# A change to a kernel

A Trainium2 kernel in raw Bass. Each change is traced through the code before it is run; then its result is given, and at the end why.

## The inputs

From the reference program:

~~~python
D_MODEL = 1024
BATCH = 1
SEQ = 512
DEPTH = 1
GRID_W = 64
CTX_LEN = 256
N_MIXERS = 4
N_MOD = 6
EPS = 1e-6
FFN_HIDDEN = -(-8 * D_MODEL // (3 * 256)) * 256
GLA_HEADS = 4
GLA_QK = D_MODEL // 2
GLA_VD = D_MODEL
GLA_DK = GLA_QK // GLA_HEADS
GLA_DV = GLA_VD // GLA_HEADS
GLA_RANK = 16
GLA_GATE_NORM = 16.0
GLA_CHUNK = 64
GLA_IN = 2 * GLA_QK + GLA_VD + D_MODEL + 2 * GLA_RANK
HY_SHORT = 3
HY_BANDS = 16
HY_EMB = 1 + 2 * HY_BANDS
HY_FILTER_DIM = 64
HY_DECAY_TARGET = 1e-2
HY_FAST_DECAY = 0.3
HY_SLOW_DECAY = 1.5
ML_HEADS = 4
ML_INNER = 2 * D_MODEL
ML_DH = ML_INNER // ML_HEADS
ML_BLOCK = 4
ML_NBLOCKS = ML_INNER // ML_BLOCK
ML_CONV = 3
ML_CHUNK = 64
S5_GROUP = 16
S5_GROUPS = D_MODEL // S5_GROUP
S5_STATE = 64
S5_DT_MIN = 1e-3
S5_DT_MAX = 1e-1
N_GLA = (DEPTH + 3) // N_MIXERS
N_HY = (DEPTH + 2) // N_MIXERS
N_ML = (DEPTH + 1) // N_MIXERS
N_S5 = DEPTH // N_MIXERS
MIX_WIDTH = D_MODEL
POOL_WIDTH = MIX_WIDTH // 2
POOL_WINDOWS = (2, 4, 8, 16)
RET_HEADS = 4
def setup_inputs(seed=0):
    out = dict(first_inputs(seed))
    for name, value in second_inputs(seed + 1).items():
        if name != "x":
            out[name + "_2"] = value
    return out
def setup_inputs(seed=0):
    import zlib
    import numpy as np
    out = dict(_drawn_inputs(seed))
    spreads = {}
    factors = {'gla_norm_g': 5.065,
     'ffn1_norm_2': 3.046,
     'pool_scale_2': 2.761,
     'ret_norm_2': 4.333,
     'ffn2_norm_2': 3.824}
    for name, (base, spread) in spreads.items():
        noise = np.random.default_rng([zlib.crc32(name.encode()), seed]).standard_normal(out[name].shape)
        drawn = base * np.exp(spread * noise) if base else spread * noise
        out[name] = jnp.asarray(drawn.astype(out[name].dtype))
    for name, factor in factors.items():
        out[name] = (out[name] * factor).astype(out[name].dtype)
    return out
~~~

## The kernel

This version passes the check below. Parts that the changes do not touch are left out, as marked.

~~~python
from contextlib import ExitStack, contextmanager
import numpy as np
import concourse.bass as bass
from concourse import mybir
ALU = mybir.AluOpType
ACT = mybir.ActivationFunctionType
F32 = mybir.dt.float32
F32R = mybir.dt.float32r
U32 = mybir.dt.uint32
P = 128
D = 1024
T = 512
TC = 256
KD = D // P
# ... lines 15 to 17 left out
CPU = UC // P
UNIT = KD * UC
EPS = 1e-6
# ... lines 21 to 28 left out
PAIRS = T // P
HR = 4
RCH = T // P
# ... lines 32 to 35 left out
for _name, _w in (("c", 2 * KD), ("mod_b", 6 * KD), ("norm_g", 4 * KD), ("b_gate", 2 * HG), ("gla_g", 2),
                  ("ffn1_g", KD), ("mix_g", KD), ("pool_scale", 4), ("ret_g", 4), ("ffn2_g", KD),
                  ("final_g", KD)):
    COLS[_name] = _n
    _n += _w
# ... lines 41 to 46 stand in the diff
    def __init__(self, eng):
        self.eng, self.n, self.i, self.per = eng, {}, None, {}
    def expect(self, sem, more=1):
        self.n[sem] = self.n.get(sem, 0) + more
    def has(self, sem):
        return self.n.get(sem, 0) > 0
    def now(self, sem, back=0):
        value = self.n.get(sem, 0) - back
        assert value > 0, str(sem)
        if self.i is not None and self.per.get(sem, 0):
            value = self.i * self.per[sem] + value
        return value
    def next(self, sem, more=1):
        self.expect(sem, more)
        return self.now(sem)
    def upto(self, sem, value):
        self.n[sem] = max(value, self.n.get(sem, 0))
        return self.now(sem)
    @contextmanager
    def loop(self, turns, per):
        start = dict(self.n)
        with self.eng.Fori(0, turns) as i:
            self.i, self.per = i, per
            yield i
            self.i = None
        for sem, n in self.n.items():
            grown = n - start.get(sem, 0)
            assert grown == per.get(sem, 0), (str(sem), grown, per.get(sem, 0))
            self.n[sem] = start.get(sem, 0) + turns * grown
        self.per = {}
def build(nc, a):
    with ExitStack() as ctx:
# ... lines 79 to 95 left out
        KB = 1024
        base = nc.sbuf_base
# ... lines 98 to 107 left out
        a_hi = place("a_hi", [P, KD, T], F32R, act_at)
        a_lo = place("a_lo", [P, KD, T], F32R, act_at + 16 * KB)
# ... lines 110 to 142 left out
        m_hi = place("m_hi", [P, KD, T], F32R, big)
        m_lo = place("m_lo", [P, KD, T], F32R, big + 16 * KB)
# ... lines 145 to 147 left out
        gr = place("gr", [P, HR, T], F32, big + 56 * KB)
# ... lines 149 to 155 left out
        ret_sq_t = [place(f"ret_sq_t{s}", [P, T], F32, big + (64 + 2 * s) * KB) for s in range(2)]
        tmp = [place(f"tmp{s}", [P, T]) for s in range(4)]
        col4 = place("col4", [P, 16])
        root4 = place("root4", [P, 16])
# ... lines 160 to 176 left out
        ident = place("ident", [P, P])
# ... lines 178 to 182 left out
        roots = place("roots", [P, T], F32, reset_at)
        bank = [ctx.enter_context(nc.psum_tensor(f"bank{b}", [P, T], F32)) for b in range(8)]
        ready = [sem(f"bank_ready{b}") for b in range(8)]
        free = [sem(f"bank_free{b}") for b in range(8)]
        raw_loaded = [sem(f"raw_loaded{s}") for s in range(2)]
        hi_done = [sem(f"weight_hi_done{s}") for s in range(2)]
        lo_done = [sem(f"weight_lo_done{s}") for s in range(2)]
        unit_used = [sem(f"unit_used{s}") for s in range(2)]
# ... lines 191 to 206 left out
        var_done, root_done, diag_done = sem("mean_square_done"), sem("inverse_root_done"), sem("diagonal_done")
        y_squared, sum_step = sem("y_squared"), sem("square_sum_step")
        y_scaled, x_added = sem("y_scaled"), sem("x_added")
        scaled, norm_hi, norm_lo = sem("norm_scaled"), sem("norm_hi_done"), sem("norm_lo_done")
        silu_done, prod_done, gate_hi, gated = sem("silu_done"), sem("product_done"), sem("gated_hi_done"), sem("gated_done")
        chunk_done, sq_done = sem("chunk_done"), sem("chunk_squared")
        pair_out = [sem(f"column_pair_out{j}") for j in range(2)]
        gate_scaled, up_scaled = sem("gate_scaled"), sem("up_scaled")
        roots_spread, roots_copied = sem("norm_roots_spread"), sem("norm_roots_copied")
        pool_step, ret_sums_done = sem("pool_step"), sem("retention_sums_done")
        pool_squared, gate_out = sem("pool_squared"), sem("retention_gate_scaled")
# ... lines 218 to 229 left out
        u_copied, pooled, mixed_hi, mixed_lo = sem("pool_input_copied"), sem("pooled_done"), sem("mixed_hi_done"), sem("mixed_lo_done")
        roped, ret_in, ret_scores = sem("rotated"), sem("retention_operand_done"), sem("retention_scores_done")
        ktok_done, r_state, v_copied = sem("key_turned"), sem("retention_state_done"), sem("v_copied")
        gate_silu, ret_sq = sem("gate_silu_done"), sem("retention_squared")
        sums_ready, roots_ready = sem("square_sums_ready"), sem("roots_spread")
# ... lines 235 to 238 left out
        silu_in, up_ready, out_ready = sem("ffn_gate_ready"), sem("ffn_up_ready"), sem("ffn_out_ready")
        proj_ready, pool_mapped, mix_out = sem("projection_ready"), sem("pool_mapped"), sem("mix_out_ready")
# ... lines 241 to 244 left out
        def col(name, j=0, n=1):
            return cols[:, COLS[name] + j:COLS[name] + j + n]
# ... lines 247 to 252 left out
        def _(sp):
# ... lines 254 to 294 left out
            def ffn(w_in, w_out):
                both = {x[s]: 1 for x in (hi_done, lo_done) for s in range(2)}
                for n in range(3):
                    load(n % 2, w_in[n])
                with cnt.loop(F // UC - 2, both) as i:
                    for n in (3, 4):
                        load(n % 2, w_in[bass.ds(i * 2 + n, 1)].rearrange("u p w -> p (u w)"))
                load(1, w_in[2 * F // UC - 1])
                with cnt.loop(D // UC, {x: 2 for x in both}) as i:
                    for j, (k0, k1) in enumerate(OUT_PARTS):
                        src = w_out[bass.ds(i, 1), :, k0 * UC:k1 * UC].rearrange("u p w -> p (u w)")
                        load(j % 2, src, (k1 - k0) * UC)
# ... lines 307 to 391 left out
        def _(pe):
            cnt = Counts(pe)
            filled = [False] * 8
# ... lines 395 to 398 left out
            def mm(out, lhs, rhs, first, last):
                return pe.matmul(out, lhs, rhs, start=first, stop=last, skip_group_check=True)
            def mm3(out, lhs, rhs, first, last):
                mm(out, lhs[0], rhs[0], first, False)
                mm(out, lhs[0], rhs[1], False, False)
                return mm(out, lhs[1], rhs[0], False, last)
            def weights(s, k, c):
                return w_hi[s][:, k, c * P:(c + 1) * P], w_lo[s][:, k, c * P:(c + 1) * P]
            def mod_map(g):
                pe.wait_ge(mod_used, 2 * g + 2)
                for j in range(4):
                    m = mm(bank[7][:, 4 * g + j:4 * g + j + 1], mod_sum[g % 2][:, j * P:(j + 1) * P], ones[:, 0:1], True, True)
                m.then_inc(mod_mapped, 1)
            def unit(s, banks, acts, by_chunk=None, says=None, roots_to=None):
                pe.wait_ge(lo_done[s], cnt.next(lo_done[s]))
                for b in banks:
                    take(b)
                order = [(k, c) for k in range(KD) for c in range(CPU)] if by_chunk else \
                        [(k, c) for c in range(CPU) for k in range(KD)]
# ... lines 418 to 428 stand in the diff
                    if roots_to is not None and order.index((k, c)) == KD - 1:
                        broadcast(roots_to, T, tmp[3], roots_spread)
            def token_sums(b, col0, src, n, first, last):
                for j in range(n // P):
                    m = mm(bank[b][:, col0 + j:col0 + j + 1], src[:, j * P:(j + 1) * P], ones[:, 0:1], first and j == 0, last)
                return m
            def broadcast(b, n, diag, says=roots_ready):
                pe.wait_ge(diag_done, cnt.next(diag_done))
                mm(bank[b][:, 0:n], ones[:], diag[:, 0:n], True, True).then_inc(says, 1)
            def stats_summed(b):
                token_sums(b, 0, sq_sum, T, True, True).then_inc(sums_ready, 1)
# ... lines 440 to 685 left out
            def term_sums(n):
                pe.wait_ge(y_terms, 14 * n + 13)
                token_sums(6, 0, dec_k[0], T, True, True).then_inc(sums_ready, 1)
                pe.wait_ge(y_terms, 14 * n + 14)
                token_sums(5, 0, dec_k[1], T, True, True)
                pe.wait_ge(sum_step, cnt.next(sum_step, KD))
                token_sums(5, PAIRS, dec_k[2], T, True, True).then_inc(sums_ready, 1)
                spread_roots(7, 0)
            def first_pair(roots_at=None):
                pe.wait_ge(lo_done[0], cnt.next(lo_done[0]))
                for u, k in PAIR_ORDER:
                    if (u, k) == (1, 0):
                        pe.wait_ge(lo_done[1], cnt.next(lo_done[1]))
                    if u == 0:
                        pe.wait_ge(norm_lo, cnt.next(norm_lo))
                    for c in range(CPU):
                        m = mm3(bank[2 * u + c][:], weights(u, k, c), (a_hi[:, k], a_lo[:, k]), k == 0, k == KD - 1)
                        if k == KD - 1:
                            m.then_inc((silu_in, up_ready)[u], 1)
                    if (u, k) == roots_at:
                        spread_roots(4, 2 * PAIRS, roots_spread)
# ... lines 707 to 713 stand in the diff
                        pe.wait_ge(gate_free, cnt.now(gate_free))
                    if first and pair:
                        if cnt.has(up_free):
                            pe.wait_ge(up_free, cnt.now(up_free))
                        first_pair((0, 5) if scaled else None)
                        cnt.expect(gate_free, CPU)
                        cnt.expect(up_free, CPU)
                        if scaled:
                            cnt.expect(gated, CPU)
                        return
                    unit(0, (0, 1), (a_hi, a_lo), norm_lo if first else None, silu_in)
                    cnt.expect(gate_free, CPU)
                    if first and scaled:
                        pe.wait_ge(sum_step, cnt.next(sum_step, KD))
# ... lines 728 to 733 stand in the diff
                        cnt.expect(gated, CPU)
                    filled[0] = filled[1] = filled[2] = filled[3] = False
                def out_body():
                    for j in range(2):
                        pe.wait_ge(pair_out[j], cnt.now(pair_out[j]))
                        for q, (k0, k1) in enumerate(OUT_PARTS):
                            s = q % 2
                            pe.wait_ge(lo_done[s], cnt.next(lo_done[s]))
                            if k1 == KF:
                                pe.wait_ge(gated, cnt.now(gated))
                            for c in range(CPU):
                                b = 4 + 2 * j + c
                                for k in range(k0, k1):
                                    m = mm3(bank[b][:], weights(s, k - k0, c), (g_hi[:, k], g_lo[:, k]), k == 0, k == KF - 1)
                                if k1 == KF:
                                    m.then_inc(out_ready, 1)
                            if k1 < KF:
                                m.then_inc(unit_used[s], 1)
                        cnt.expect(pair_out[j])
# ... lines 753 to 764 left out
            def x_summed():
                pe.wait_ge(sum_step, cnt.next(sum_step, KD))
                stats_summed(6)
# ... lines 768 to 796 left out
            def pool_map(g):
                pe.wait_ge(pooled, cnt.next(pooled))
                if g:
                    pe.wait_ge(mixed_lo, cnt.upto(mixed_lo, g))
                mm(bank[6][:], pool_w[:, g], pool_u[g][:], True, True).then_inc(pool_mapped, 1)
            def ret_scores_of(h):
                pe.wait_ge(ret_in, cnt.next(ret_in, 2))
                if h:
                    pe.wait_ge(ret_scores, cnt.upto(ret_scores, h))
                for t in range(RCH):
                    s = slice(t * P, (t + 1) * P)
                    m = mm(bank[4][:, s], kr[:, h, s], qr[:, h, s], True, True)
                m.then_inc(ret_scored, 1)
                if h:
                    pe.wait_ge(ktok_done, cnt.upto(ktok_done, h))
                for t in range(RCH):
                    m = pe.transpose(bank[5][:, t * P:(t + 1) * P], ret_k[h % 2][:, t * P:(t + 1) * P], ident[:])
                m.then_inc(ret_keys, 1)
            def ret_states_of(h):
                pe.wait_ge(ktok_done, cnt.upto(ktok_done, h + 1))
                if h:
                    pe.wait_ge(r_state, cnt.upto(r_state, 3 * h))
                for t in range(RCH - 1):
                    m = mm(bank[7][:, t * P:(t + 1) * P], ret_kt[h % 2][:, t * P:(t + 1) * P], vr[:, t, h * P:(h + 1) * P], True, True)
                m.then_inc(ret_kv, 1)
            def ret_out_of(h):
                b = h % 2
                if h >= 2:
                    pe.wait_ge(ret_o, cnt.upto(ret_o, h - 1))
                pe.wait_ge(ret_scores, cnt.upto(ret_scores, h + 1))
                for t in range(RCH):
                    s = slice(t * P, (t + 1) * P)
                    mm(bank[b][:, s], vr[:, t, h * P:(h + 1) * P], ret_p[h % 2][:, s], t == 0, False)
                for t in range(1, RCH):
                    s = slice(t * P, (t + 1) * P)
                    pe.wait_ge(r_state, cnt.upto(r_state, 3 * h + t))
                    m = mm(bank[b][:, s], rstate[:, h % 2, t - 1], ret_q[h % 2][:, s], False, t == RCH - 1)
# ... lines 834 to 880 stand in the diff
        def _(act):
            cnt = Counts(act)
            def split_hi(s):
                act.wait_ge(raw_loaded[s], cnt.next(raw_loaded[s], 16))
                nc.scalar.activation(flat(w_hi[s]), flat(w_raw[s]), ACT.Copy).then_inc(hi_done[s], 1)
            def stream_squares(src, n, chunks, pair=0):
                for m in chunks:
# ... lines 888 to 891 left out
                    nc.scalar.activation(tmp[pair + m % 2][:, 0:n], src[:, m], ACT.Square).then_inc(sq_streamed, 1)
                if KD - 1 in chunks:
                    cnt.expect(streamed_sum, 2)
            def norm_his(dst, n, shift=None, chunks=range(KD)):
                for m in chunks:
                    act.wait_ge(scaled, cnt.next(scaled))
# ... lines 898 to 1051 left out
            def y_parts(n, m, b, done):
# ... lines 1053 to 1056 left out
                nc.scalar.activation((tmp[0] if m else dec_k[0])[:], bank[b][:], ACT.Square).then_inc(done, 1)
                act.wait_ge(y_gained, KD * n + m + 1)
                if m >= 2:
                    act.wait_ge(sum_step, KD * n + m)
                nc.scalar.activation((tmp[2] if m else dec_k[2])[:], y[:, m], ACT.Square).then_inc(y_squared, 1)
            for n in range(4):
                for c in range(CPU):
                    m = CPU * n + c
                    b = (2, 3, 0, 1)[m % 4]
                    act.wait_ge(ready[b], cnt.next(ready[b]))
# ... lines 1067 to 1081 stand in the diff
                    if first and pair:
                        act.wait_ge(silu_in, CPU if not scaled else cnt.next(silu_in, CPU))
                        split_hi(0)
                    elif first and scaled:
                        act.wait_ge(silu_in, cnt.next(silu_in, CPU))
                        split_hi(0)
                        copy_roots(5)
                    if not scaled and cnt.has(gated):
                        act.wait_ge(gated, cnt.now(gated))
                    for c in range(CPU):
                        if scaled:
                            act.wait_ge(gate_scaled, cnt.next(gate_scaled))
                            nc.scalar.activation(tmp[c][:], tmp[c][:], ACT.Silu).then_inc(silu_done, 1)
                        else:
                            act.wait_ge(silu_in, cnt.next(silu_in))
                            nc.scalar.activation(tmp[c][:], bank[c][:], ACT.Silu).then_inc(silu_done, 1)
                    if not (first and (scaled or pair)):
                        split_hi(0)
                    act.wait_ge(up_ready, cnt.next(up_ready, CPU))
                    if not scaled:
                        cnt.expect(gated, CPU)
# ... lines 1103 to 1108 stand in the diff
                        split_hi(1)
                        if not (final and j == 1):
                            act.wait_ge(unit_used[0], cnt.next(unit_used[0]))
                            split_hi(0)
                            if scaled:
                                act.wait_ge(out_ready, cnt.next(out_ready, CPU))
                            else:
                                for c in range(CPU):
                                    act.wait_ge(out_ready, cnt.next(out_ready))
                                    y_parts(1, 4 * i + 2 * j + c, 4 + 2 * j + c, pair_out[j] if c else chunk_done)
                group(True)
                with cnt.loop(F // UC - 1, {raw_loaded[0]: 16, raw_loaded[1]: 16, up_ready: CPU,
                                            **({gate_scaled: CPU} if scaled else {silu_in: CPU, gated: CPU})}):
                    group()
# ... lines 1123 to 1135 stand in the diff
            ffn(scaled=False, pair=True)
            split_hi(1)
            for m in range(KD):
                act.wait_ge(x_added, KD + m + 1)
# ... lines 1140 to 1150 stand in the diff
            copy_roots(6)
            act.wait_ge(proj_ready, cnt.next(proj_ready, CPU))
            split_hi(1)
            for n in range(2, 6):
                act.wait_ge(proj_ready, cnt.next(proj_ready, CPU))
                split_hi(n % 2)
            for n in range(2):
                for b in (2 * n, 2 * n + 1):
                    act.wait_ge(ready[b], cnt.next(ready[b]))
                    for j in range(2):
                        t = 2 * (b % 2) + j
                        nc.scalar.activation(vr[:, t, n * UC:(n + 1) * UC], bank[b][:, j * UC:(j + 1) * UC], ACT.Copy,
                                             scale=root4[:, t:t + 1]).then_inc(v_copied, 1)
                split_hi(n)
            def pool_upper(g):
                act.wait_ge(pool_mapped, cnt.next(pool_mapped))
                nc.scalar.activation(m_hi[:, g], bank[6][:], ACT.Copy, scale=col("pool_scale", g)).then_inc(mixed_hi, 1)
# ... lines 1168 to 1195 stand in the diff
                act.wait_ge(scaled, cnt.next(scaled))
                nc.scalar.activation(m_hi[:, 4 + h], gr[:, h], ACT.Copy).then_inc(mixed_hi, 1)
            for n in range(4):
# ... lines 1199 to 1205 stand in the diff
        @block.vector
        def _(dve):
            cnt = Counts(dve)
            V = nc.vector
            def split_lo(s):
                dve.wait_ge(hi_done[s], cnt.next(hi_done[s]))
                V.tensor_tensor(flat(w_lo[s]), flat(w_raw[s]), flat(w_hi[s]).bitcast(F32), ALU.subtract).then_inc(lo_done[s], 1)
# ... lines 1213 to 1231 left out
            def mean_square(b, n, width):
                dve.wait_ge(sums_ready, cnt.next(sums_ready))
                V.tensor_scalar(col4[:, 0:n], bank[b][:, 0:n], 1.0 / width, EPS, ALU.mult, ALU.add).then_inc(var_done, 1)
            def diagonal(dst, n, c0=0):
                V.tensor_tensor(dst[:, 0:n * P].rearrange("p (t q) -> p t q", q=P), spread(ident[:], 1, [P, n, P]),
                                spread(root4[:, c0:c0 + n], 2, [P, n, P]), ALU.mult).then_inc(diag_done, 1)
# ... lines 1238 to 1387 left out
            def block_factors():
# ... lines 1389 to 1391 left out
                for d in range(2):
                    to, frm = (slice(1, PAIRS), slice(0, PAIRS - 1))[::1 if d == 0 else -1]
                    first = 0 if d == 0 else PAIRS - 1
# ... lines 1395 to 1575 left out
            def x_lower(m, gains):
                dve.wait_ge(norm_hi, cnt.next(norm_hi))
                V.scalar_tensor_tensor(a_lo[:, m], xT[:, m], gains(m), a_hi[:, m].bitcast(F32),
                                       ALU.mult, ALU.subtract).then_inc(norm_lo, 1)
                cnt.expect(norm_lo)
# ... lines 1581 to 1586 left out
            def sum_pair(banks, chunks, half, to_x, j, squares):
# ... lines 1588 to 1591 left out
                for c in range(CPU):
                    out = pair_out[j] if c else chunk_done
                    if half:
                        dve.wait_ge(out_ready, cnt.next(out_ready))
                    else:
                        dve.wait_ge(mix_out, cnt.next(mix_out))
# ... lines 1598 to 1600 left out
                    else:
                        V.scalar_tensor_tensor(at[c], b, 0.5 if half else 1.0, at[c], ALU.mult, ALU.add).then_inc(out, 1)
                    cnt.expect(out)
                    if squares:
                        dve.wait_ge(out, cnt.now(out))
                        dve.wait_ge(sum_step, cnt.now(sum_step))
                        V.tensor_tensor(tmp[c][:], at[c], at[c], ALU.mult).then_inc(sq_done, 1)
# ... lines 1608 to 1614 stand in the diff
                        if scaled:
                            dve.wait_ge(roots_copied, cnt.next(roots_copied))
                    else:
                        split_lo(1)
                    if first and scaled and not pair:
                        x_roots(5)
                    if scaled:
                        for c in range(CPU):
# ... lines 1623 to 1625 left out
                            V.tensor_tensor(tmp[c][:], bank[c][:], roots[:], ALU.mult).then_inc(gate_scaled, 1)
                    if not (first and (scaled or pair)):
                        split_lo(0)
                    for c in range(CPU):
                        dve.wait_ge(up_ready, cnt.next(up_ready))
                        if scaled:
                            V.tensor_tensor(tmp[2 + c][:], bank[2 + c][:], roots[:], ALU.mult).then_inc(up_scaled, 1)
                            cnt.expect(up_scaled)
                        else:
# ... lines 1635 to 1638 left out
                            V.tensor_tensor(tmp[2 + c][:], tmp[c][:], bank[2 + c][:], ALU.mult).then_inc(prod_done, 1)
                            cnt.expect(prod_done)
                            V.tensor_tensor(hidden(g_hi, m0, c), tmp[c][:], bank[2 + c][:], ALU.mult).then_inc(gate_hi, 1)
                            cnt.expect(gate_hi)
                    if scaled:
                        for c in range(CPU):
                            dve.wait_ge(silu_done, cnt.next(silu_done))
                            dve.wait_ge(up_scaled, cnt.now(up_scaled, 1 - c))
                            V.tensor_tensor(tmp[2 + c][:], tmp[2 + c][:], tmp[c][:], ALU.mult).then_inc(prod_done, 1)
                            cnt.expect(prod_done)
                        for c in range(CPU):
                            dve.wait_ge(prod_done, cnt.now(prod_done, 1 - c))
                            V.tensor_scalar(hidden(g_hi, m0, c), tmp[2 + c][:], 1.0, None, ALU.mult).then_inc(gate_hi, 1)
                            cnt.expect(gate_hi)
                    for c in range(CPU):
                        dve.wait_ge(prod_done, cnt.now(prod_done, 1 - c))
                        dve.wait_ge(gate_hi, cnt.now(gate_hi, 1 - c))
                        V.tensor_tensor(hidden(g_lo, m0, c), tmp[2 + c][:], hidden(g_hi, m0, c).bitcast(F32), ALU.subtract).then_inc(gated, 1)
                        cnt.expect(gated)
# ... lines 1658 to 1663 stand in the diff
                            split_lo(0)
                        if not to_x:
                            for c in range(CPU):
                                cnt.expect(out_ready)
                                done = pair_out[j] if c else chunk_done
                                cnt.expect(done)
# ... lines 1670 to 1676 stand in the diff
                        return t[:, m0 + c]
                    return t[:, bass.ds(m0 * CPU + (CPU + c), 1)].rearrange("p o t -> p (o t)")
                group(0, True)
                for j in range(2):
                    V.memset(sq_sum[:, j * (T // 2):(j + 1) * (T // 2)], 0.0).then_inc(pair_out[j], 1)
                    cnt.expect(pair_out[j])
                with cnt.loop(F // UC - 1, {hi_done[0]: 1, hi_done[1]: 1, up_ready: CPU, silu_done: CPU,
                                            prod_done: CPU, gate_hi: CPU, gated: CPU, silu_in: CPU,
                                            **({up_scaled: CPU} if scaled else {})}) as i:
                    group(i)
                dve.wait_ge(gated, cnt.now(gated))
# ... lines 1688 to 1701 stand in the diff
                if m < KD:
                    y_by_root(1, m)
# ... lines 1704 to 1711 stand in the diff
            def pool_input(n):
                for c in range(CPU):
                    b = CPU * n + c
                    dve.wait_ge(proj_ready, cnt.next(proj_ready))
                    V.tensor_tensor(pool_u[b][:], bank[b][:], roots[:], ALU.mult).then_inc(u_copied, 1)
            def rotate(n):
                dst = kr if n < 4 else qr
                for c in range(CPU):
# ... lines 1720 to 1722 left out
                    dve.wait_ge(proj_ready, cnt.next(proj_ready))
# ... lines 1724 to 1729 left out
                    V.tensor_tensor(dst[:, h], dst[:, h], t[:], ALU.add).then_inc(roped, 1)
# ... lines 1731 to 1747 left out
            def ret_inputs(h):
                for out, x, r in ((ret_q[h % 2], qr, 0), (ret_k[h % 2], kr, 1)):
                    V.tensor_tensor(out[:].rearrange("p (t q) -> p t q", q=P), x[:, h].rearrange("p (t q) -> p t q", q=P),
                                    spread(decay[:, r, h], 1, [P, RCH, P]), ALU.mult).then_inc(ret_in, 1)
            def ret_decayed_scores(h):
                dve.wait_ge(ret_scored, cnt.next(ret_scored))
                V.tensor_tensor(ret_p[h % 2][:].rearrange("p (t q) -> p t q", q=P), bank[4][:].rearrange("p (t q) -> p t q", q=P),
                                spread(decay[:, 2, h], 1, [P, RCH, P]), ALU.mult).then_inc(ret_scores, 1)
            def ret_state(h):
                whole = float((1.0 - 2.0 ** (-5.0 - h)) ** P)
                dve.wait_ge(ret_kv, cnt.next(ret_kv))
                r = rstate[:, h % 2]
                V.tensor_scalar(r[:, 0], bank[7][:, 0:P], 1.0, None, ALU.mult).then_inc(r_state, 1)
                cnt.expect(r_state)
                for t in (1, 2):
                    dve.wait_ge(r_state, cnt.now(r_state))
                    V.scalar_tensor_tensor(r[:, t], r[:, t - 1], whole, bank[7][:, t * P:(t + 1) * P], ALU.mult, ALU.add).then_inc(r_state, 1)
                    cnt.expect(r_state)
            def ret_gated(h):
                dve.wait_ge(ret_sq, cnt.next(ret_sq))
                if h == 0:
                    dve.wait_ge(gate_silu, cnt.upto(gate_silu, 1))
                dve.wait_ge(gate_silu, cnt.upto(gate_silu, h + 1))
                V.scalar_tensor_tensor(gr[:, h], bank[h % 2][:], col("ret_g", h), gr[:, h], ALU.mult, ALU.mult).then_inc(ret_o, 1)
                cnt.expect(ret_o)
            def pool_lower(g):
# ... lines 1774 to 1783 stand in the diff
            dve.wait_ge(pooled, 4)
# ... lines 1785 to 1813 stand in the diff
            dve.wait_ge(ret_o, cnt.now(ret_o))
            for h in range(HR):
                dve.wait_ge(roots_ready, cnt.next(roots_ready))
                V.tensor_tensor(gr[:, h], gr[:, h], bank[4 + h][:], ALU.mult).then_inc(scaled, 1)
                if h:
                    head_lower(h - 1)
            head_lower(HR - 1)
# ... lines 1821 to 1831 stand in the diff
                V.scalar_tensor_tensor(y_ffn[:, m], xT[:, m], col("final_g", m), bank[6][:], ALU.mult, ALU.mult).then_inc(out_done, 1)
def _units(w):
    n = w.shape[1] // UC
# ... lines 1835 to 1921 left out
~~~

## The check

Each version is built for the chip and then run in the instruction-level simulator with its race detector on. The run must end, and the outputs must be finite and agree with the reference within bounds. A version can fail by a data race, a semaphore race, a deadlock, NaN or inf, wrong values, a read of memory that it has not written, or a refusal by the build. The simulator fills memory that was never written with NaN and refuses most reads of bytes that still belong to an earlier tile.

## Change 1, to the kernel above

~~~diff
--- before.py
+++ after.py
@@ -41,6 +41,7 @@
 NCOLS = _n
 GATE_ORDER = [d * HG + h for h in range(HG) for d in range(2)]
 MOD_PARTS = 16
+MIX_BANKS = ((2, 3), (0, 1), (4, 5), (2, 3))
 PAIR_ORDER = ((0, 0), (0, 1), (1, 0), (0, 2), (1, 1), (0, 3), (0, 4), (1, 2), (0, 5), (1, 3), (0, 6), (0, 7),
               (1, 4), (1, 5), (1, 6), (1, 7))
 class Counts:
@@ -418,11 +419,6 @@
                 for k, c in order:
                     if by_chunk is norm_lo and c == 0:
                         pe.wait_ge(norm_lo, cnt.next(norm_lo))
-                    if by_chunk is mixed_lo and c == 0 and k == KD - HR:
-                        for h in range(HR):
-                            broadcast(4 + h, T, tmp[h])
-                    if by_chunk is mixed_lo and c == 0 and k >= KD - HR:
-                        pe.wait_ge(mixed_lo, cnt.upto(mixed_lo, k + 1))
                     m = mm3(bank[banks[c]][:], weights(s, k, c), (acts[0][:, k], acts[1][:, k]), k == 0, k == KD - 1)
                     if k == KD - 1:
                         m.then_inc(says or ready[banks[c]], 1)
@@ -707,7 +703,7 @@
                 filled[0] = filled[1] = filled[2] = filled[3] = False
             term_sums(0)
             spread_roots(4, PAIRS)
-            def ffn(scaled=True, pair=False, unroll=False):
+            def ffn(scaled=True, pair=False, unroll=False, up_after=None):
                 gate_free, up_free = (gate_scaled, up_scaled) if scaled else (silu_done, gated)
                 def group(first=False):
                     if cnt.has(gate_free):
@@ -728,6 +724,8 @@
                         token_sums(5, 0, sq_sum, T, True, True).then_inc(sums_ready, 1)
                     if cnt.has(up_free):
                         pe.wait_ge(up_free, cnt.now(up_free))
+                    if first and up_after:
+                        pe.wait_ge(*up_after)
                     unit(1, (2, 3), (a_hi, a_lo), None, up_ready, roots_to=5 if first and scaled else None)
                     cnt.expect(up_free, CPU)
                     if scaled:
@@ -834,47 +832,80 @@
                 m.then_inc(ret_o_ready, 1)
             def ret_sums_of(h):
                 pe.wait_ge(ret_sq, cnt.next(ret_sq))
-                return token_sums(6, RCH * h, ret_sq_t[h % 2], T, True, True)
+                return token_sums(7, 3 * P + RCH * h, ret_sq_t[h % 2], T, True, True)
+            def gate_chunk(i):
+                s, c = i // CPU, i % CPU
+                if c == 0:
+                    pe.wait_ge(lo_done[s], cnt.next(lo_done[s]))
+                if i >= CPU:
+                    pe.wait_ge(gate_silu, cnt.upto(gate_silu, gates_before + i - 1))
+                for k in range(KD):
+                    m = mm3(bank[2 + c][:], weights(s, k, c), (a_hi[:, k], a_lo[:, k]), k == 0, k == KD - 1)
+                m.then_inc(proj_ready, 1)
+            def mix_part(n, ks):
+                for k in ks:
+                    pe.wait_ge(mixed_lo, cnt.upto(mixed_lo, k + 1))
+                    for c in range(CPU):
+                        m = mm3(bank[MIX_BANKS[n][c]][:], weights(n % 2, k, c), (m_hi[:, k], m_lo[:, k]), k == 0, k == KD - 1)
+                        if k == KD - 1:
+                            m.then_inc(mix_out, 1)
+            gates_before = cnt.n.get(gate_silu, 0)
             pe.wait_ge(v_copied, cnt.next(v_copied, 8))
-            filled[2] = filled[3] = False
             ret_scores_of(0)
-            unit(0, (2, 3), (a_hi, a_lo), says=proj_ready)
+            gate_chunk(0)
             ret_states_of(0)
+            ret_scores_of(1)
+            gate_chunk(1)
+            ret_out_of(0)
             pool_map(0)
-            ret_scores_of(1)
-            ret_out_of(0)
+            ret_states_of(1)
+            gate_chunk(2)
+            ret_out_of(1)
             pool_map(1)
-            pe.wait_ge(gate_silu, cnt.next(gate_silu, CPU))
-            filled[2] = filled[3] = False
-            unit(1, (2, 3), (a_hi, a_lo), says=proj_ready)
-            ret_states_of(1)
-            pool_map(2)
             ret_scores_of(2)
-            ret_out_of(1)
-            pool_map(3)
+            gate_chunk(3)
+            pe.wait_ge(r_state, cnt.upto(r_state, 6))
+            ret_sums_of(0).then_inc(ret_sums_done, 1)
+            ret_sums_of(1).then_inc(ret_sums_done, 1)
             ret_states_of(2)
             ret_scores_of(3)
+            pool_map(2)
+            pe.wait_ge(lo_done[0], cnt.next(lo_done[0]))
+            pe.wait_ge(gate_silu, cnt.upto(gate_silu, gates_before + 4))
+            mix_part(0, (0,))
             ret_out_of(2)
             ret_states_of(3)
-            pe.wait_ge(mixed_lo, cnt.upto(mixed_lo, 4))
-            ret_sums_of(0).then_inc(ret_sums_done, 1)
-            ret_sums_of(1).then_inc(ret_sums_done, 1)
+            pool_map(3)
+            mix_part(0, (1, 2))
             ret_out_of(3)
+            mix_part(0, (3,))
             ret_sums_of(2)
             ret_sums_of(3).then_inc(sums_ready, 1)
+            pe.wait_ge(lo_done[1], cnt.next(lo_done[1]))
             pe.wait_ge(ret_o, cnt.upto(ret_o, HR))
-            pe.wait_ge(gate_silu, cnt.next(gate_silu, CPU))
+            mix_part(1, range(3))
+            pe.wait_ge(root_done, 12)
+            for h in range(HR):
+                for t in range(RCH):
+                    c = RCH * h + t
+                    m = mm(bank[4 + h][:, t * P:(t + 1) * P], root4[:, c:c + 1].to_broadcast([P, P]), ident[:], True, True)
+                m.then_inc(roots_ready, 1)
+            mix_part(1, (3,))
+            mix_part(0, range(4, KD))
+            mix_part(1, range(4, KD))
             base = [cnt.n.get(pair_out[j], 0) for j in range(2)]
-            for n in range(4):
-                for b in range(4):
-                    filled[b] = False
-                if n >= 2:
-                    pe.wait_ge(pair_out[n % 2], cnt.upto(pair_out[n % 2], base[n % 2] + 1))
-                unit(n % 2, ((0, 1), (2, 3))[n % 2], (m_hi, m_lo), mixed_lo if n == 0 else None, mix_out)
-            for j in range(2):
-                pe.wait_ge(pair_out[j], cnt.upto(pair_out[j], base[j] + 2))
-            for b in range(4):
+            pe.wait_ge(lo_done[0], cnt.next(lo_done[0]))
+            mix_part(2, range(KD))
+            pe.wait_ge(lo_done[1], cnt.next(lo_done[1]))
+            pe.wait_ge(pair_out[0], cnt.upto(pair_out[0], base[0] + 1))
+            mix_part(3, range(KD))
+            pe.wait_ge(pair_out[1], cnt.upto(pair_out[1], base[1] + 1))
+            for b in range(8):
                 filled[b] = False
+            cnt.expect(pair_out[0])
+            cnt.expect(pair_out[1])
+            ffn(unroll=True, up_after=(pair_out[1], base[1] + 2))
+            x_summed()
             ffn(unroll=True)
             x_summed()
         @block.scalar
@@ -1067,15 +1098,15 @@
                     y_parts(0, m, b, y_squared)
                 split_hi(n % 2)
             cnt.expect(sum_step, KD)
-            def x_upper(gains):
-                for m in range(KD):
+            def x_upper(gains, chunks):
+                for m in chunks:
                     done = pair_out[m // 2 % 2] if m % 2 else chunk_done
                     act.wait_ge(done, cnt.next(done))
                     nc.scalar.activation(a_hi[:, m], xT[:, m], ACT.Copy, scale=gains(m)).then_inc(norm_hi, 1)
             def copy_roots(b):
                 act.wait_ge(roots_spread, cnt.next(roots_spread))
                 nc.scalar.activation(roots[:], bank[b][:], ACT.Copy).then_inc(roots_copied, 1)
-            def ffn(scaled=True, final=False, pair=False):
+            def ffn(scaled=True, final=False, pair=False, next_gains=None):
                 def group(first=False):
                     if not (first and pair):
                         split_hi(1)
@@ -1103,6 +1134,9 @@
                 def out_body(final=False, i=None):
                     for j in range(2):
                         split_hi(1)
+                        p = 2 * i + j - 1 if i is not None else -1
+                        if next_gains is not None and p >= 0:
+                            x_upper(next_gains, (CPU * p, CPU * p + 1))
                         act.wait_ge(unit_used[0], cnt.next(unit_used[0]))
                         split_hi(0)
                         act.wait_ge(unit_used[1], cnt.next(unit_used[1]))
@@ -1123,13 +1157,9 @@
                 if final:
                     out_body()
                     out_body(True)
-                elif not scaled:
+                else:
                     out_body(i=0)
                     out_body(i=1)
-                else:
-                    with cnt.loop(2, {raw_loaded[0]: 64, raw_loaded[1]: 64, unit_used[0]: 4, unit_used[1]: 2,
-                                      out_ready: 2 * CPU}):
-                        out_body()
                 if scaled:
                     cnt.expect(silu_in, F // P - CPU)
             norm_his(a_hi, T, lambda m: mod[:, 3 * KD + m, 0:1])
@@ -1140,11 +1170,11 @@
                 nc.scalar.activation(a_hi[:, m], xT[:, m], ACT.Copy, scale=col("ffn1_g", m)).then_inc(norm_hi, 1)
                 if m == 5:
                     copy_roots(4)
-            ffn(pair=True)
             cnt.expect(chunk_done, KD // 2)
             for j in range(2):
                 cnt.expect(pair_out[j], 4)
-            x_upper(lambda m: col("mix_g", m))
+            ffn(pair=True, next_gains=lambda m: col("mix_g", m))
+            x_upper(lambda m: col("mix_g", m), (6, 7))
             split_hi(1)
             act.wait_ge(proj_ready, cnt.next(proj_ready, CPU))
             split_hi(0)
@@ -1168,28 +1198,30 @@
             def turned(h):
                 act.wait_ge(ret_keys, cnt.next(ret_keys))
                 nc.scalar.activation(ret_kt[h % 2][:], bank[5][:], ACT.Copy).then_inc(ktok_done, 1)
-            def gate_unit(n):
-                for c in range(CPU):
-                    act.wait_ge(gate_out, cnt.next(gate_out))
-                    g = gr[:, CPU * n + c]
-                    nc.scalar.activation(g, g, ACT.Silu).then_inc(gate_silu, 1)
-                pool_upper(2 * n)
-                split_hi(n)
+            def gate_chunk(i):
+                act.wait_ge(gate_out, cnt.next(gate_out))
+                nc.scalar.activation(gr[:, i], gr[:, i], ACT.Silu).then_inc(gate_silu, 1)
             def ret_square(h):
                 act.wait_ge(ret_o_ready, cnt.next(ret_o_ready))
                 nc.scalar.activation(ret_sq_t[h % 2][:], bank[h % 2][:], ACT.Square).then_inc(ret_sq, 1)
             turned(0)
-            gate_unit(0)
+            gate_chunk(0)
             turned(1)
+            gate_chunk(1)
+            split_hi(0)
             ret_square(0)
+            pool_upper(0)
+            gate_chunk(2)
+            ret_square(1)
             pool_upper(1)
-            gate_unit(1)
             turned(2)
-            ret_square(1)
-            pool_upper(3)
+            gate_chunk(3)
+            split_hi(1)
             turned(3)
+            pool_upper(2)
             act.wait_ge(ret_sums_done, 1)
             ret_square(2)
+            pool_upper(3)
             act.wait_ge(ret_sums_done, 2)
             ret_square(3)
             for h in range(HR):
@@ -1199,7 +1231,9 @@
                 act.wait_ge(mix_out, cnt.next(mix_out, CPU))
                 if n < 3:
                     split_hi(n % 2)
-            x_upper(lambda m: col("ffn2_g", m))
+                if n:
+                    x_upper(lambda m: col("ffn2_g", m), (CPU * n - 2, CPU * n - 1))
+            x_upper(lambda m: col("ffn2_g", m), (6, 7))
             for j in range(2):
                 cnt.expect(pair_out[j])
             ffn(final=True)
@@ -1608,7 +1642,7 @@
                         dve.wait_ge(sq_done, cnt.next(sq_done))
                         V.tensor_tensor(sq_sum[:], sq_sum[:], tmp[c][:], ALU.add).then_inc(sum_step, 1)
                     cnt.expect(sum_step)
-            def ffn(to_x, scaled=True, last_ffn=False, pair=False):
+            def ffn(to_x, scaled=True, last_ffn=False, pair=False, next_gains=None):
                 def group(m0, first=False):
                     if first and pair:
                         split_lo(0)
@@ -1658,6 +1692,10 @@
                 def out_body(i, final=False):
                     for j in range(2):
                         split_lo(1)
+                        p = 2 * i + j - 1
+                        if next_gains is not None and p >= 0:
+                            x_lower(CPU * p, next_gains)
+                            x_lower(CPU * p + 1, next_gains)
                         split_lo(0)
                         split_lo(1)
                         if not (final and j == 1):
@@ -1670,7 +1708,7 @@
                                 m = 4 * i + 2 * j + c
                                 y_terms_of(1, m, (done, cnt.now(done)), 2 * KD + m + 1)
                             continue
-                        chunks = [bass.ds(i * 4 + (2 * j + c), 1) if not isinstance(i, int) else 4 * i + 2 * j + c for c in range(CPU)]
+                        chunks = [4 * i + 2 * j + c for c in range(CPU)]
                         sum_pair((4 + 2 * j, 5 + 2 * j), chunks, True, to_x, j, last_ffn or not to_x)
                 def hidden(t, m0, c):
                     if isinstance(m0, int):
@@ -1688,14 +1726,9 @@
                 if last_ffn:
                     out_body(0)
                     out_body(1, True)
-                elif not to_x:
+                else:
                     out_body(0)
                     out_body(1)
-                else:
-                    with cnt.loop(2, {hi_done[0]: 4, hi_done[1]: 4, out_ready: 2 * CPU, chunk_done: 2,
-                                      sum_step: 2 * CPU, pair_out[0]: 1, pair_out[1]: 1,
-                                      **({} if to_x else {sq_done: 2 * CPU})}) as i:
-                        out_body(i)
             ffn(False, scaled=False, pair=True)
             residual_roots(1)
             for m in range(KD + 2):
@@ -1704,8 +1737,8 @@
                 if m >= 2:
                     x_lower(m - 2, lambda m: col("ffn1_g", m))
             dve.wait_ge(root_done, cnt.next(root_done))
-            ffn(True, pair=True)
-            for m in range(KD):
+            ffn(True, pair=True, next_gains=lambda m: col("mix_g", m))
+            for m in (6, 7):
                 x_lower(m, lambda m: col("mix_g", m))
             split_lo(1)
             x_roots(6)
@@ -1774,10 +1807,9 @@
                 dve.wait_ge(mixed_hi, cnt.next(mixed_hi))
                 V.scalar_tensor_tensor(m_lo[:, g], bank[6][:], col("pool_scale", g), m_hi[:, g].bitcast(F32),
                                        ALU.mult, ALU.subtract).then_inc(mixed_lo, 1)
-            def gate_input(n):
-                for c in range(CPU):
-                    dve.wait_ge(proj_ready, cnt.next(proj_ready))
-                    V.tensor_tensor(gr[:, CPU * n + c], bank[2 + c][:], roots[:], ALU.mult).then_inc(gate_out, 1)
+            def gate_input(i):
+                dve.wait_ge(proj_ready, cnt.next(proj_ready))
+                V.tensor_tensor(gr[:, i], bank[2 + i % CPU][:], roots[:], ALU.mult).then_inc(gate_out, 1)
             ret_inputs(0)
             ret_inputs(1)
             split_lo(1)
@@ -1785,29 +1817,30 @@
             ret_decayed_scores(0)
             gate_input(0)
             ret_state(0)
+            ret_decayed_scores(1)
+            gate_input(1)
+            split_lo(0)
+            ret_gated(0)
             pool_lower(0)
-            split_lo(0)
-            ret_decayed_scores(1)
-            ret_gated(0)
+            ret_inputs(2)
+            ret_state(1)
+            gate_input(2)
+            ret_gated(1)
             pool_lower(1)
-            ret_inputs(2)
-            gate_input(1)
-            ret_state(1)
-            pool_lower(2)
+            ret_decayed_scores(2)
+            ret_inputs(3)
+            gate_input(3)
             split_lo(1)
-            ret_decayed_scores(2)
-            ret_gated(1)
-            pool_lower(3)
-            ret_inputs(3)
             ret_state(2)
             ret_decayed_scores(3)
+            pool_lower(2)
             ret_gated(2)
             ret_state(3)
+            pool_lower(3)
             ret_gated(3)
-            mean_square(6, HR * RCH, P)
+            dve.wait_ge(sums_ready, cnt.next(sums_ready))
+            V.tensor_scalar(col4[:, 0:HR * RCH], bank[7][:, 3 * P:3 * P + HR * RCH], 1.0 / P, EPS, ALU.mult, ALU.add).then_inc(var_done, 1)
             dve.wait_ge(root_done, cnt.next(root_done))
-            for h in range(HR):
-                diagonal(tmp[h], RCH, RCH * h)
             def head_lower(h):
                 dve.wait_ge(mixed_hi, cnt.next(mixed_hi))
                 V.tensor_tensor(m_lo[:, 4 + h], gr[:, h], m_hi[:, 4 + h].bitcast(F32), ALU.subtract).then_inc(mixed_lo, 1)
@@ -1821,11 +1854,11 @@
             V.memset(sq_sum[:], 0.0).then_inc(dve_step, 1)
             dve.wait_ge(dve_step, cnt.next(dve_step))
             for n in range(4):
-                sum_pair((2 * (n % 2), 2 * (n % 2) + 1), (CPU * n, CPU * n + 1), False, True, n % 2, False)
+                sum_pair(MIX_BANKS[n], (CPU * n, CPU * n + 1), False, True, n % 2, False)
                 if n < 3:
                     split_lo(n % 2)
-            for m in range(KD):
-                x_lower(m, lambda m: col("ffn2_g", m))
+                for m in ((), (0, 1), (2, 3), (4, 5, 6, 7))[n]:
+                    x_lower(m, lambda m: col("ffn2_g", m))
             ffn(True, last_ffn=True)
             stats(6, tmp[3])
             for m in range(KD):
~~~

### Trace

1. Hunks in order.
- Top: `MIX_BANKS` is added.
- PE `unit`: the `mixed_lo` branches are removed.
- PE `ffn`: gains `up_after`, a wait before `unit(1, (2, 3), ...)`.
- PE retention and mix: sums move to bank 7 columns 384 on. The gate goes chunk by chunk into banks 2 and 3, and the mix runs in parts over `MIX_BANKS`. Root spreading takes `root4` directly into banks 4 to 7. The ending changes around `ffn` and `x_summed`.
- ACT: `x_upper` takes `chunks`, `ffn` takes `next_gains`, the `out_body` loop is unrolled, and the retention order is new.
- DVE: the mirror of these. The diagonals into `tmp[h]` are gone, the sums are read from bank 7, and `x_lower` is interleaved.
- SP: no hunk.

2. Does the new retention order form a cycle? By hand, first head:
- PE `ret_scores_of(0)` needs `ret_in` 2, which DVE gives at once. `gate_chunk(0)` needs `lo_done[0]`, whose split is in left-out lines.
- `ret_states_of(0)` needs `ktok_done` 1 from `turned(0)`. `ret_scores_of(1)` needs `ret_scores` 1 from `ret_decayed_scores(0)`.
- `ret_out_of(0)` needs `r_state` 3 from `ret_state(0)`, which follows `gate_input(0)`.

Middle: `gate_chunk(2)` needs `gate_silu` before+1 from ACT `gate_chunk(0)`. DVE `gate_input(2)` needs the third `proj_ready`, and nothing before it on PE needs a later DVE step. `ret_scores_of(2)` needs `ret_in` 6 from `ret_inputs(2)`, issued before `ret_state(1)`.

Last: `ret_out_of(3)` needs `ret_o` 2 and `r_state` 12. DVE reaches `ret_state(3)` after `ret_gated(2)`, which needs `ret_sq` 3. ACT gives that after `ret_sums_done` 1, set before `ret_states_of(2)`. The chain runs through.

3. Is bank 7 shared unsafely by sums and states? The first sums follow `pe.wait_ge(r_state, cnt.upto(r_state, 6))`, so DVE has finished heads 0 and 1. The later sums follow `ret_out_of(3)`, which waits for `r_state` 12. PSUM bits cleared by each start flag hurt nothing here: each sum and state is a single matmul, and the Trainium skill's PSUM page says a start clears bits, not data.

4. Are the double buffers reused too early?
- `ret_inputs(2)` rewrites slot 0 after `ret_gated(0)`, which needs `ret_sq` 1 and so a finished `ret_out_of(0)`.
- `turned(2)` follows `ret_keys` 3, behind `ret_states_of(0)` on PE, whose matmuls complete in program order by the TensorE page.
- `ret_square(2)` waits for `ret_sums_done` 1.
- `split_hi(0)` overwrites gate weights after ACT `gate_chunk(1)`, hence after the second `proj_ready`.

All ordered.

5. Banks of the mix.
- Part 0 writes 2 and 3 after `gates_before + 4`.
- Part 1 writes 0 and 1 after `ret_o` 4.
- The root spreading into 4 to 7 comes after `ret_scores` 4 (bank 4), `ktok_done` 4 (bank 5), `mixed_lo` 4 (bank 6) and `root_done` 12 (bank 7).
- Part 2 writes 4 and 5 after part 0 has waited for `mixed_lo` 8, so DVE has read all four spread banks.
- Part 3 writes 2 and 3 after `pair_out[0]` base+1.

Whether 12 is the right absolute `root_done` rests on left-out increments; that stays open. The spread itself gives out[m, n] = root4[n] through `ident`, all default-dtype SBUF operands. The removed `diag_done` increments (4) match the removed broadcasts (4), and `roots_ready` is still incremented 4 times.

6. Interleaved `x_upper`/`x_lower` in the second `ffn`: at i=0, j=1, p=0, ACT waits for `chunk_done` and `pair_out[0]` from `sum_pair` of j=0. That needs PE output j=0, whose splits all came earlier in both queues. At i=1, p becomes 1 and 2; chunks 6 and 7 come after. All eight chunks are covered once, in order. `a_hi` was last read by the up/gate units, which precede `out_ready`. This closes.

7. The PE ending. The hunk adds:
`ffn(unroll=True, up_after=(pair_out[1], base[1] + 2))`
`x_summed()`
and then keeps as context:
`ffn(unroll=True)`
`x_summed()`
Is this a reading slip? The header says 47 old and 80 new lines. The hunk has 22 context, 25 removed and 58 added lines, so 22+25=47 and 22+58=80. The two old lines really remain, and PE now calls `ffn` twice after the mix, where it called it once.

8. Do the other engines have a matching second call? After the mix, ACT has only `ffn(final=True)` and DVE only `ffn(True, last_ffn=True)`, followed by `stats(6, tmp[3])` and the final output. Neither the ACT nor the DVE hunks add a call there, and SP has no hunk, so no more weights are loaded. The passing code had one PE call to match, so counts were balanced.

9. Follow the extra call. The first one consumes the final splits: all gate/up units and output parts, with `sum_step` up by KD. `x_summed` then serves the closing root. In the second call, `group(True)` first meets waits on values already reached, such as `gate_scaled`. It then enters `unit(0, (0, 1), ..., norm_lo ...)`, which does `pe.wait_ge(lo_done[0], cnt.next(lo_done[0]))`. That value is one above all that DVE's `split_lo(0)` ever makes.

Could a spare split satisfy it? The change moves splits but adds none: the retention and mix hunks have `split_lo(0)` and `split_lo(1)` in the same number as before. Even one spare would leave `norm_lo` wanting eight more `x_lower` results, and DVE has no more. PE stops there for ever.

10. Would anything be met earlier? The bank and buffer checks above closed, `up_after` covers the reading of banks 2 and 3 by the fourth `sum_pair`, and banks 0 and 1 are covered by `pair_out[1]` base+1. A wrong 12 for `root_done` would be a possible fault only. The builder's `Counts` assertions compare growth inside a loop and require a count above 0; the extra call meets both, so it does not by itself trip them.

11. Weighing: the duplicated PE `ffn` waits on `lo_done[0]` and `norm_lo` increments that no engine issues, on every schedule. The forecast is a hang of the tensor queue after the outputs have been computed; the open `root_done` count ranks below it.

Verdict before the run: it deadlocks (chance of passing: 3 in 100).

### Result

The version deadlocked.

~~~text
DeadlockException: Deadlock detected!
simulate(): machine quiescent with 5 timeline(s) still parked — deadlock:
  The program has branches, so an instruction said to be still to come may never run.
  Core 0: PE is stuck at I-6000 (EventSemaphore, just before kernel.py:401): weight_lo_done0 (Sem120) is 72 and must be >= 73. Everything found on this core that adds to it has run; DVE I-9414 (TensorTensor, kernel.py:1246) is the last in program order.
  Core 0: SP is stuck at I-9456 (EventSemaphore, just after kernel.py:321): barrier_Pool_Activation_PE_DVE_SP_release (Sem97) is 0 and must be >= 1. PL I-9459 (EventSemaphore) would add 4, but comes 1 instruction after I-9458, where PL is stuck.
  Core 0: PL is stuck at I-9458 (EventSemaphore, just after kernel.py:329): barrier_Pool_Activation_PE_DVE_SP_gather (Sem96) is 3 and must be >= 4. PE I-9451 (Drain, just after kernel.py:401) would add 1, but comes 748 instructions after I-6000, where PE is stuck.
  Core 0: ACT is stuck at I-9450 (EventSemaphore, just after kernel.py:916): barrier_Pool_Activation_PE_DVE_SP_release (Sem97) is 0 and must be >= 1. PL I-9459 (EventSemaphore) would add 4, but comes 1 instruction after I-9458, where PL is stuck.
  Core 0: DVE is stuck at I-9454 (EventSemaphore, just after kernel.py:1865): barrier_Pool_Activation_PE_DVE_SP_release (Sem97) is 0 and must be >= 1. PL I-9459 (EventSemaphore) would add 4, but comes 1 instruction after I-9458, where PL is stuck.
~~~

## Trying a fix

Steps 7 to 9 found this. PE at I-6000 wants `weight_lo_done0` at 73, while DVE's last increment leaves 72. The retained `ffn(unroll=True)` and `x_summed()` have no partners. Only that pair is to go, since the preceding pair carries the change's `up_after`.

~~~diff
--- before.py
+++ after.py
@@ -906,6 +906,4 @@
             cnt.expect(pair_out[1])
             ffn(unroll=True, up_after=(pair_out[1], base[1] + 2))
-            x_summed()
-            ffn(unroll=True)
             x_summed()
         @block.scalar
~~~

PE then makes one `ffn` call and one `x_summed()` after the mix, matching ACT and DVE, so nothing asks for a 73rd `weight_lo_done0`. The other engines had already reached the final barrier, so no earlier wait is short of increments. The patch adds no count or space. What could still show is a wrong value, which the deadlock may have hidden; the printed orderings make that unlikely. Chance of passing: 88 in 100.

The patched version passed the check.

The pass confirms that the surplus call was the only fault that the check meets; the patched version was not run on a chip. The patch cures it: PE makes one feed-forward pass after the mix, as ACT and DVE do, and the change's `up_after` stays. No overlap or other part of the change is given up. The possible fault that the forecast left open, over `root_done` 12, did not show.

## Why change 1 failed

A wait needs an increment that some engine issues. The rule comes from the code and the message. Before the change, one `ffn(unroll=True)` on PE after the mix matched one call each on ACT and DVE, which kept the counts balanced. The Trainium skill's page on debugging hangs names unsatisfiable semaphore waits as a cause, so a chip would hang too (not run).

The trace in hindsight. Steps 7 to 9 decided it: they read the duplicate call from the context lines, checked it by the hunk's line count, matched it against the single ACT and DVE calls, and followed it to the wait that the message reports. Step 2 leaned on left-out lines for the first gate split. Step 5 left the absolute `root_done` 12 open; the patched version keeps `pe.wait_ge(root_done, 12)` and passes, so the simulator accepts it. The pass likewise agrees with the closures on banks, retention order and interleaved splits, for the simulator only.

To carry over. When a change inserts a new form of a per-engine call next to the old one, read the context lines too and count that call on every engine's queue: a surplus consumer waits for increments that no producer issues.
